# Two-layer trunk: feed-forwards around RWKV/differential-attention and NSA/mLSTM mixers

A Trainium2 kernel in Tile, and a series of changes to it. Each change is traced through the code, then its result is given.

Each of two layers runs a gated feed-forward, a mixer (`mix0` or `mix1`) and a second feed-forward over 512 tokens, with the 1024 features held as eight column blocks `self.x[k]`. Most weights arrive by DMA in `raw` tiles and are split into float32r high and low parts in the three-slot `wsp` pool, and `mm3` sums three products of the parts in a PSUM bank. PSUM tiles take their tags from `TURNS` in the feed-forwards and from `STREAMS0` or `STREAMS1` in the mixers. The squares of the blocks are summed in `self.acc`, from which `set_rstd` or `finish` computes the RMS factor. Tile orders engines by the recorded reads and writes of each tile, and a tile takes one of the slots that `BUFS` gives its name, or one slot by default.

## The inputs

The reference program's inputs, by name, type and shape:

~~~text
x: float32 [1, 512, 1024]
ffa_norm: float32 [2, 1024]
ffa_gate: float32 [2, 1024, 2816]
ffa_up: float32 [2, 1024, 2816]
ffa_down: float32 [2, 2816, 1024]
mix_norm: float32 [2, 1024]
ffb_norm: float32 [2, 1024]
ffb_gate: float32 [2, 1024, 2816]
ffb_up: float32 [2, 1024, 2816]
ffb_down: float32 [2, 2816, 1024]
ab_w_in: float32 [1, 1024, 3328]
ab_w_out: float32 [1, 1024, 1024]
diff_lam: float32 [1, 4, 64]
diff_subln: float32 [1, 128]
rwkv_mu: float32 [1, 1792]
rwkv_w0: float32 [1, 512]
rwkv_w2: float32 [1, 64, 512]
rwkv_a0: float32 [1, 512]
rwkv_a2: float32 [1, 64, 512]
rwkv_g2: float32 [1, 128, 512]
rwkv_kk: float32 [1, 512]
rwkv_ka: float32 [1, 512]
rwkv_rk: float32 [1, 8, 64]
rwkv_lnw: float32 [1, 512]
rwkv_lnb: float32 [1, 512]
cd_w_in: float32 [1, 1024, 2848]
cd_w_out: float32 [1, 1024, 1024]
nsa_pe_k: float32 [1, 32, 64]
nsa_w1_k: float32 [1, 2048, 256]
nsa_w2_k: float32 [1, 256, 64]
nsa_pe_v: float32 [1, 32, 64]
nsa_w1_v: float32 [1, 2048, 256]
nsa_w2_v: float32 [1, 256, 64]
mlstm_conv_w: float32 [1, 4, 512]
mlstm_conv_b: float32 [1, 512]
mlstm_ig_b: float32 [1, 4]
mlstm_fg_b: float32 [1, 4]
mlstm_norm: float32 [1, 512]
final_norm: float32 [1024]
~~~

## The kernel

This version passes the check below. Parts that the changes do not touch are left out, as marked.

~~~python
import math
from contextlib import ExitStack, contextmanager, nullcontext
import numpy as np
import concourse.bass as bass
import concourse.tile as tile
from concourse import mybir
F32 = mybir.dt.float32
FR = mybir.dt.float32r
BF = mybir.dt.bfloat16
AF = mybir.ActivationFunctionType
ALU = mybir.AluOpType
AX = mybir.AxisListType
P = 128
T = 512
NT = T // P
D = 1024
KD = D // P
DFF = 2816
NF = DFF // P
HF = NF // 2
EPS = 1e-6
NEG = -1e30
LC = 64
NCH = T // LC
EH = math.exp(-0.5)
N_CMP = 31
LEVELS = (2, 4, 8, 16)
def _rope(pos):
    inv = (10000.0 ** (-np.arange(0, 64, 2, dtype=np.float32) / 64)).astype(np.float32)
    ang = np.asarray(pos, np.float32)[:, None] * inv[None, :]
    ang = np.concatenate([ang, ang], axis=-1).astype(np.float32)
    sgn = np.concatenate([-np.ones(32, np.float32), np.ones(32, np.float32)])
    cos, sin = np.cos(ang).T, np.sin(ang).T
    return np.tile(cos, (2, 1)), np.tile(sin, (2, 1)), np.tile(sin * sgn[:, None], (2, 1))
def _pack(parts):
    cols, at = [], {}
    n = 0
    for name, a in parts:
        a = np.asarray(a, np.float32).reshape(P, -1)
        at[name] = (n, a.shape[1])
        n += a.shape[1]
        cols.append(a)
    return np.ascontiguousarray(np.concatenate(cols, axis=1)), at
def _constants():
# ... lines 45 to 55 left out
    rwkv = [
# ... lines 57 to 61 left out
        ("reset", np.tile((np.arange(T) % LC != 0), (P, 1))),
    ]
    end = 16 * np.arange(N_CMP) + 31
    ccos, csin, _ = _rope(end)
    tok = np.arange(NT)[None, :, None] * P + p[:, None, None]
    valid = np.zeros((P, NT, 32), bool)
    valid[:, :, :N_CMP] = end[None, None, :] <= tok
    nsa = [
        ("ccos", np.concatenate([ccos, np.zeros((P, 1))], axis=1)),
# ... lines 71 to 75 left out
CONST = _constants()
HALF = (slice(0, 64), slice(64, 128))
LAM0 = 0.8 - 0.6 * math.exp(-0.3 * 0)
H64 = lambda ap: ap.rearrange("p (c t) -> p c t", t=LC)
BUFS = {
    "": {"raw": 3, "wsp": 3, "tmp": 3},
    "ffn": {"xi": NT, "xn": 2, "g": 2, "u": 2, "hhi": HF, "hlo": HF},
    "m0": {"rkv": 4, "wag": 2, "tr": 4, "pc": 2, "AR": 2, "Sr0": 2, "Sr1": 2, "X": 3, "Y": 2, "w1": 2, "S": 7, "Sq": 2,
           "bonus": 1, "dq": 1, "dk": 1, "sm_m": 4, "sm_e": 2, "smT": 1, "z": 4, "ss": 2, "junk": 1},
    "m1": {"mqk": 4, "og": 4, "pair": 2, "mz": 3, "pe": 2, "pe_raw": 2, "nqs": 2, "nk": 2, "nkl": 2, "nv": 2, "ce": 2, "cst": 2, "nz": 3, "ethi": 2,
           "etlo": 2, "sm_m": 2, "sm_e": 5, "mvt": 1},
}
BANKS = {"mm": 2, "s": 2, "t": 2, "ov": 1, "ms": 1}
TURNS = ("mm", "s", "t", "ov", "mm", "s", "t", "ms")
STREAMS0 = {"mm": "mm", "pi": "s", "s": "t", "pc": "ov", "py": "ms", "aux": "ms"}
STREAMS1 = {"aux": "ms", **{n: n for n in BANKS}}
AHEAD = {"inv": 200, "chain": 700}
AHEAD1 = {"k": 20, "comp": 100, "head": 50}
ORDER0 = [("in", 0), ("prep", 0), ("in", 1), ("inv", 0), ("din", 0), ("in", 2), ("chain", 0), ("inv", 1), ("attn", 0),
          ("chain", 1), ("in", 3), ("inv", 2), ("chain", 2), ("din", 1), ("out", 0), ("attn", 1), ("din", 2), ("attn", 2),
          ("din", 3), ("inv", 3), ("attn", 3), ("out", 1), ("out", 2), ("chain", 3), ("out", 3)]
ORDER1 = [("v", 0), ("kvc", 0), ("k", 0), ("q", 0), ("q", 1), ("comp", 0), ("gates", 0), ("v", 1), ("q", 2),
          ("q", 3), ("og", 0), ("k", 1), ("nsa", 3), ("qk", 0), ("qk", 1), ("qk", 2), ("nsa", 2), ("og", 1), ("og", 2),
          ("qk", 3), ("og", 3), ("act", 0), ("val", 0), ("head", 0), ("nsa", 1), ("val", 1), ("head", 1), ("nsa", 0), ("val", 2),
          ("head", 2), ("val", 3), ("head", 3), ("outc", 0), ("outm", 0)]
OUT_LAST = ORDER1[-1][0]
SCALE_DVE = ((1, 1), (3, 1))
class Trunk:
    def __init__(self, ctx, tc, a):
        self.tc, self.nc, self.a = tc, tc.nc, a
        nc = self.nc
        pool = lambda name, bufs, **kw: ctx.enter_context(tc.tile_pool(name=name, bufs=bufs, **kw))
        self.cp = pool("cp", 1)
        self.xp = pool("xp", KD)
        self.xwp = pool("xwp", KD)
        self.raw = pool("raw", BUFS[""]["raw"])
        self.wsp = pool("wsp", BUFS[""]["wsp"])
        self.tmp = pool("tmp", BUFS[""]["tmp"])
        self.ps = pool("ps", 1, space=bass.MemoryType.PSUM)
        self.x, self.vecs = [None] * KD, {}
        self.xw = [None] * KD
        self.rstd = None
        self.table, self.looked_up = None, []
        self.norm_next = True
        arr, at = CONST["main"]
        main = self.cp.tile([P, arr.shape[1]], F32, name="c_main")
        self.main = lambda name: main[:, at[name][0]:at[name][0] + P]
        self.ident, self.ones, self.causal_t = self.main("ident"), self.main("ones"), self.main("causal_t")
        self.load_main = lambda c0, c1: nc.sync.dma_start(main[:, c0:c1], a["c_main"][:, c0:c1])
        self.eps = self.cp.tile([P, 1], F32, name="eps")
        nc.vector.memset(self.eps, EPS)
        self.identb = self.cp.tile([P, P], BF, name="identb")
        self.causal = self.cp.tile([P, 2 * P], BF, name="causal")
    @contextmanager
    def phase(self, name, streams):
        with self.tc.tile_pool(name=name, bufs=1, reuse_waits="tile") as pool:
            self.pool, self.streams, self.turn, self.bufs = pool, streams, 0, BUFS[name]
            yield pool
    def psum(self, stream="mm"):
        if isinstance(self.streams, dict):
            tag = self.streams[stream]
        elif stream == "aux":
            tag = TURNS[-1]
        else:
            tag = self.streams[self.turn % len(self.streams)]
            self.turn += 1
        return self.ps.tile([P, T], F32, name="ps", tag="ps_" + tag, bufs=BANKS[tag])
    def temp(self):
        return self.tmp.tile([P, T], F32, name="t", tag="t")
    def tile(self, name, shape=(P, T), dt=F32):
        return self.pool.tile(list(shape), dt, name=name, bufs=self.bufs.get(name, 1))
    def behind(self, ins, before):
        for b in before:
            self.tc.add_manual_dep(ins.ins, b.ins.name, mybir.DependencyInfo(
                mybir.DependencyClass.NoSync, mybir.DependencyReason.DATA), reason="table")
        return ins
    def act(self, *args, **kw):
        ins = self.nc.scalar.activation(*args, **kw)
        if self.table is not None:
            self.behind(ins, [self.table])
        self.looked_up.append(ins)
    def use_table(self, name):
        load = self.nc.scalar.preload_act_table_set(name)
        self.table = self.behind(load, self.looked_up)
        self.looked_up = []
    def log_exp_table(self):
        self.use_table("natural_log_exp_and_others")
    def load_const(self, pool, name):
        arr, at = CONST[name]
        t = pool.tile([P, arr.shape[1]], F32, name=f"c_{name}")
        self.nc.sync.dma_start(t, self.a[f"c_{name}"])
        return {k: t[:, o:o + n] for k, (o, n) in at.items()}, at
    def load_vectors(self, rows, dma):
        nc = self.nc
        total = sum(n for _, _, n in rows)
        vr = self.tile("vr", (total, P))
# ... lines 172 to 177 left out
        vecs = self.cp.tile([P, total], F32, name="vecs_" + rows[0][0])
# ... lines 179 to 183 left out
    def late_vectors(self):
# ... lines 185 to 201 left out
        ], self.nc.gpsimd.dma_start)
    def vec(self, name, i):
        return self.vecs[name][:, i:i + 1]
    def mm3(self, out, w, x, start, stop):
        mm = self.nc.tensor.matmul
        mm(out, w[0], x[0], start=start, stop=False)
        mm(out, w[0], x[1], start=False, stop=False)
        mm(out, w[1], x[0], start=False, stop=stop)
    def weights(self, srcs, shape):
        nc = self.nc
        n = shape[0] * shape[1]
        view = lambda t: t[:, :n].rearrange("p (k c) -> p k c", k=shape[0])
        raw = self.raw.tile([P, D], F32, name="wraw")
        if sum(src[1].shape[-1] * src[1].shape[0] for src in srcs) < shape[1] * P:
            nc.gpsimd.memset(raw, 0.0)
        for c, src, *r0 in srcs:
            r0 = r0[0] if r0 else 0
            nc.sync.dma_start(view(raw)[r0:r0 + src.shape[0], :, c:c + src.shape[-1]], src)
        hi = self.wsp.tile([P, D], FR, name="whi")
        lo = self.wsp.tile([P, D], FR, name="wlo")
        nc.scalar.activation(hi[:, :n], raw[:, :n], AF.Copy)
        nc.vector.tensor_sub(lo[:, :n], raw[:, :n], hi[:, :n].bitcast(F32))
        return view(hi), view(lo)
    def column_weights(self, w, *cols):
        if len(cols) == 1 and isinstance(cols[0], int):
            cols = ((0, cols[0], P),)
        return self.weights([(o, w[:, c:c + n].rearrange("(k p) c -> p k c", p=P)) for o, c, n in cols], (KD, P))
    def split_x(self, src, k, scale=None):
        nc = self.nc
        hi = self.xwp.tile([P, T], FR, name="xhi", tag="xhi")
        lo = self.xwp.tile([P, T], FR, name="xlo", tag="xlo")
        if scale is None:
            nc.scalar.activation(hi, src, AF.Copy)
            nc.vector.tensor_sub(lo, src, hi.bitcast(F32))
        else:
            nc.scalar.activation(hi, src, AF.Copy, scale=scale)
            nc.vector.scalar_tensor_tensor(lo, src, scale, hi.bitcast(F32), op0=ALU.mult, op1=ALU.subtract)
        return hi, lo
    def set_x(self, k, xt, norm=None):
        nc = self.nc
        self.x[k], self.norm_next = xt, norm is not None
        if norm is not None:
            self.xw[k] = self.split_x(xt, k, norm(k))
        self.add_square(k)
        if k == KD - 1 and norm is not None:
            self.set_rstd()
    def add_square(self, k):
        nc = self.nc
        sq = self.temp()
        nc.scalar.activation(sq, self.x[k], AF.Square)
        if k == 0:
            self.acc = sq
        else:
            (nc.gpsimd if self.norm_next else nc.vector).tensor_add(self.acc, self.acc, sq)
    def set_rstd(self):
        nc = self.nc
        p = self.psum("aux")
        with self.tc.high_priority(-20):
            nc.tensor.matmul(p, self.ones, self.acc, start=True, stop=True)
        s = self.temp()
        self.act(s, p, AF.Sqrt, bias=self.eps, scale=1.0 / D)
        self.rstd = self.cp.tile([P, T], F32, name="rstd")
        nc.vector.reciprocal(self.rstd, s)
    def load_x(self, norm, first=()):
        nc, a = self.nc, self.a
        self.load_main(0, P)
        xs = [self.tile("xi", (P, D)) for t in range(NT)]
        nc.sync.dma_start(xs[0], a["x"][0, :P, :])
        self.load_vectors([("ffa", a["ffa_norm"].rearrange("l (r p) -> (l r) p", p=P), 16)], nc.sync.dma_start)
        for t in range(1, NT):
            nc.sync.dma_start(xs[t], a["x"][0, t * P:(t + 1) * P, :])
        ps = [self.psum("mm" if k < KD - 1 else "aux") for k in range(KD)]
        for k, p in enumerate(ps):
            for t in range(NT):
                nc.tensor.transpose(p[:, t * P:(t + 1) * P], xs[t][:, k * P:(k + 1) * P], self.ident)
        def keep(k):
            self.x[k] = self.xp.tile([P, T], F32, name="x")
            nc.scalar.activation(self.x[k], ps[k], AF.Copy)
        self.ready = []
        for k, p in enumerate(ps):
            self.xw[k] = self.split_x(p, k, norm(k))
            if k < len(first):
                self.ready.append(self.column_weights(first[k], 0))
                keep(k)
        for k in range(len(first), KD):
            keep(k)
    def after_load(self):
        nc = self.nc
        self.load_main(P, 4 * P)
        for k in range(KD):
            self.add_square(k)
        self.set_rstd()
        nc.vector.tensor_copy(self.identb, self.ident)
        nc.vector.memset(self.causal[:, :P], 0.0)
        nc.vector.tensor_copy(self.causal[:, P:], self.main("causal"))
        self.late_vectors()
    def ffn(self, wg, wu, wd, norm, load=None, out=None):
        nc = self.nc
        with self.phase("ffn", TURNS if load is None else TURNS[:-1]):
            if load is not None:
                self.load_x(load, (wg, wu))
            for half in range(2):
                hs = []
                for i in range(HF):
                    ft = half * HF + i
                    ws = [self.ready.pop(0) if self.ready else self.column_weights(w, ft * P) for w in (wg, wu)]
                    pg, pu = self.psum(), self.psum()
                    cut = KD - 1 if ft == 0 else KD
                    for k0, k1 in ((0, cut), (cut, KD)):
                        for p, w in zip((pg, pu), ws):
                            for k in range(k0, k1):
                                self.mm3(p, (w[0][:, k], w[1][:, k]), self.xw[k], k == 0, k == KD - 1)
                    if self.rstd is None:
                        self.after_load()
                    g = self.tile("g")
                    nc.vector.tensor_mul(g, pg, self.rstd)
                    self.act(g, g, AF.Silu)
                    u = self.tile("u")
                    nc.vector.tensor_mul(u, pu, self.rstd)
                    nc.vector.tensor_mul(u, u, g)
                    hi, lo = self.tile("hhi", dt=FR), self.tile("hlo", dt=FR)
                    nc.scalar.activation(hi, u, AF.Copy)
                    nc.vector.tensor_sub(lo, u, hi.bitcast(F32))
                    hs.append((hi, lo))
                for dp in range(0, KD, 2):
                    pd = [self.psum(), self.psum()]
                    for i0 in range(0, HF, 4):
                        n = min(4, HF - i0)
                        r0 = (half * HF + i0) * P
                        w = self.weights([(0, wd[r0:r0 + n * P, dp * P:dp * P + 256].rearrange(
                            "(k p) c -> p k c", p=P))], (n, 256))
                        for j, p in enumerate(pd):
                            for i in range(n):
                                self.mm3(p, (w[0][:, i, j * P:j * P + P], w[1][:, i, j * P:j * P + P]), hs[i0 + i],
                                         i0 + i == 0, i0 + i == HF - 1)
                    for j, p in enumerate(pd):
                        x = self.x[dp + j]
                        nc.vector.scalar_tensor_tensor(x, p, 0.5, x, op0=ALU.mult, op1=ALU.add)
                        if half:
                            self.set_x(dp + j, x, norm)
                            if out is not None:
                                self.finish_part(dp + j)
            if out is not None:
                self.finish(out)
    def project(self, *cols):
        w = self.column_weights(self.w_in, *cols)
        p = self.psum("mm")
        for k in range(KD):
            self.mm3(p, (w[0][:, k], w[1][:, k]), self.xw[k], k == 0, k == KD - 1)
        return p
    def scaled(self, name, *cols, scale=None):
        p = self.project(*cols)
        t = self.tile(name) if name else self.temp()
        if scale is None:
            self.nc.vector.tensor_mul(t, p, self.rstd)
        else:
            self.nc.vector.scalar_tensor_tensor(t, p, scale, self.rstd, op0=ALU.mult, op1=ALU.mult)
        return t
    def out_project(self, w, rows, outs, last, norm, ring=None):
        nc = self.nc
        os_, ws = [], []
        if ring:
            ohi, olo = [self.tile(ring, (P, 2, T), FR).rearrange("p a t -> p (a t)") for _ in range(2)]
        else:
            ohi = self.wsp.tile([P, D], FR, name="whi")
            olo = self.wsp.tile([P, D], FR, name="wlo")
        for i, (r, o) in enumerate(zip(rows, outs)):
            hi, lo = ohi[:, i * T:(i + 1) * T], olo[:, i * T:(i + 1) * T]
            nc.scalar.activation(hi, o, AF.Copy)
# ... lines 371 to 375 left out
        for d in range(KD):
# ... lines 377 to 381 left out
            if last:
                self.set_x(d, x, norm)
    def out_project4(self, w, r0, rows, outs, parts, last, norm):
        nc = self.nc
        os_ = list(zip(*[sum(t, []) for t in parts]))
# ... lines 387 to 401 left out
    def rope(self, t, out):
        nc = self.nc
        sw = self.temp()
        for b in range(4):
            nc.sync.dma_start(sw[b * 32:b * 32 + 32, :], t[(b ^ 1) * 32:(b ^ 1) * 32 + 32, :])
        nc.vector.tensor_mul(sw, sw, self.trig["sin"])
        nc.vector.tensor_mul(out, t, self.trig["cos"])
        nc.vector.tensor_add(out, out, sw)
        return out
    def to_tokens(self, t, out, stream, rows=P):
        nc = self.nc
        p = self.psum(stream)
        for i in range(NT):
            nc.tensor.transpose(p[:, i * rows:(i + 1) * rows], t[:rows, i * P:(i + 1) * P], self.ident[:rows, :rows])
        nc.scalar.activation(out, p[:, :NT * rows].rearrange("p (a b) -> p a b", b=rows), AF.Copy)
        return out
    def to_columns(self, toks, stream):
        p = self.psum(stream)
        for i, t in enumerate(toks):
            self.nc.tensor.transpose(p[:, i * P:(i + 1) * P], t, self.ident)
        return p
    def softmax_rows(self, score, G, i, z):
# ... lines 424 to 434 left out
        m = self.tile("sm_m", (P, 4))
        nc.vector.tensor_reduce(m[:, :G], s[:, :G * n].rearrange("p (h t) -> p h t", t=n), AX.X, ALU.max, negate=True)
        e = self.tile("sm_e")
# ... lines 438 to 440 left out
    def transpose_rows(self, e, n, stream):
        nc = self.nc
        p = self.psum(stream)
        for j in range(n):
            nc.tensor.transpose(p[:, j * P:(j + 1) * P], e[:, j * P:(j + 1) * P], self.ident)
        t = self.tile("smT", (P, NT, P))
        nc.vector.tensor_copy(t[:, :n, :].rearrange("p a b -> p (a b)"), p[:, :n * P])
        return t
    def mix0(self, norm):
        a = self.a
        self.w_in, w_out = a["ab_w_in"][0], a["ab_w_out"][0]
        with self.phase("m0", STREAMS0):
# ... lines 453 to 456 left out
            self.dkl = [self.tile("dkl", (P, 2, T), FR)]
# ... lines 458 to 483 left out
    def shifted(self, c0, row, name):
        nc = self.nc
        p = self.project(c0)
        pr = self.tile("pr", (P, T + 1))
        nc.vector.memset(pr[:, 0:1], 0.0)
        nc.vector.tensor_mul(pr[:, 1:], p, self.rstd)
        t = self.temp()
        nc.scalar.activation(t, pr[:, :T], AF.Copy, scale=self.vec("mu", row))
        out = self.tile(name)
        nc.vector.scalar_tensor_tensor(out, pr[:, 1:], self.mu1[:, row:row + 1], t, op0=ALU.mult, op1=ALU.add)
        return out
    def rwkv_low(self):
        nc = self.nc
        self.mu1 = self.tile("mu1", (P, 14))
        nc.vector.tensor_scalar(self.mu1, self.vecs["mu"], -1.0, 1.0, op0=ALU.mult, op1=ALU.add)
        self.gneps = self.tile("gneps", (P, 2))
        nc.vector.memset(self.gneps[:, 0:1], 64e-5)
        nc.vector.memset(self.gneps[:, 1:2], 1e-12)
        wa = self.shifted(6 * T, 12, "wa")
        gl = self.shifted(6 * T + P, 13, "gl")
        self.act(wa[:64, :], wa[:64, :], AF.Tanh)
        self.act(gl, gl, AF.Sigmoid)
        return wa, gl
    def rwkv_in(self, hp):
        return {"in": [self.shifted((3 + i) * T + hp * P, 4 * i + hp, "rkv") for i in range(3)]}
    def rwkv_prep(self, hp, R, low):
# ... lines 510 to 515 left out
        wag = R["wag"] = self.tile("wag", (P, 2, P))
# ... lines 517 to 521 left out
        sig = self.tile("tr")
# ... lines 523 to 525 left out
        av = self.tile("tr")
# ... lines 527 to 529 left out
        s = self.tile("tr")
        nc.vector.tensor_tensor_scan(s, K0["reset"], sig, 0.0, ALU.mult, ALU.add)
        end = H64(s)[:, :, LC - 1:LC]
        pc = R["pc"] = self.tile("pc", (P, NCH))
        self.act(pc, end.rearrange("p c o -> p (c o)"), AF.Exp, scale=-EH)
        d = self.tile("tr")
        nc.vector.tensor_sub(H64(d), H64(s), end.to_broadcast([P, NCH, LC]))
        AR = R["AR"] = self.tile("AR", (P, NCH, P))
        BK = R["BK"] = self.tile("BK", (P, NCH, P))
# ... lines 539 to 563 left out
        bonus = R["bonus"] = self.tile("bonus")
        nc.vector.tensor_mul(bonus, p, v)
    def rwkv_inverse(self, R):
# ... lines 567 to 569 left out
        AR, BK = R["AR"], R["BK"]
# ... lines 571 to 574 left out
        for j in range(2):
            Sa.append(self.tile(f"Sa{j}", square))
            Sr.append(self.tile(f"Sr{j}", square))
# ... lines 578 to 587 left out
        A, X, Y = [self.tile(n, square) for n in "AXY"]
# ... lines 589 to 593 left out
        def products(lhs, rhs):
            p = self.psum("pi")
            for c in range(NCH):
                for h in HALF:
                    mm(p[h, c * LC:(c + 1) * LC], lhs[h, c, :], rhs[h, c, :], start=True, stop=True)
            return H64(p)
        for li in range(len(LEVELS)):
            yield
            p = products(A, X)
            W = self.tile("W", square)
            nc.vector.tensor_mul(W, p, bc(K0["lev"][:, li * LC:(li + 1) * LC]))
            p = products(Y, W)
            X2, Y2 = self.tile("X", square), self.tile("Y", square)
            nc.vector.tensor_add(X2, X, p)
            nc.vector.transpose(flat(Y2), flat(X2))
            X, Y = X2, Y2
# ... lines 610 to 612 left out
        Q = self.tile("W", square)[:, :, :32]
# ... lines 614 to 626 left out
    def rwkv_chain(self, hp, R, low):
# ... lines 628 to 633 left out
        BT = self.tile("BT", (P, NCH, P))
# ... lines 635 to 639 left out
        UV = self.tile("UV", (P, NCH, P))
        vs = self.tile("BV").rearrange("p (m o t) -> p m o t", o=2, t=LC)
# ... lines 642 to 657 left out
        BV = self.tile("BV")
        nc.scalar.activation(BV, p, AF.Copy)
        S, Ss = None, []
        for c in range(NCH):
            w1 = BV[:, c * LC:(c + 1) * LC]
            if S is not None:
# ... lines 664 to 666 left out
                w2 = self.tile("w1", (P, LC))
# ... lines 668 to 674 left out
            if c < NCH - 1:
# ... lines 676 to 678 left out
                S2 = self.tile("S", (P, LC))
# ... lines 680 to 682 left out
                else:
                    sd = self.tile("Sq", (P, LC))
# ... lines 685 to 687 left out
                S = S2
# ... lines 689 to 697 left out
        y, q = self.tile("BV"), self.tile("W", (P, NCH, LC)).rearrange("p c x -> p (c x)")
# ... lines 699 to 711 left out
        out = self.tile("ob")
        nc.vector.tensor_mul(out, p, y)
        return out
    def diff_lambda(self):
# ... lines 716 to 719 left out
        ls = self.tile("ls", (P, 2))
# ... lines 721 to 723 left out
        self.nlam = self.tile("nlam", (P, 1))
        nc.vector.tensor_sub(self.nlam, ls[:, 1:2], ls[:, 0:1])
        nc.vector.tensor_scalar(self.nlam, self.nlam, -LAM0, None, op0=ALU.add)
        self.sub8 = self.tile("sub8", (P, 1))
        nc.vector.tensor_scalar(self.sub8, self.vec("subln", 0), 1.0 - LAM0, None, op0=ALU.mult)
    def diff_in(self, h):
# ... lines 730 to 732 left out
        q = self.tile("dq", (P, 2, T), FR)
# ... lines 734 to 738 left out
        k, kl = self.tile("dk", (P, 2, T), FR), self.dkl[0]
# ... lines 740 to 743 left out
        v = self.to_tokens(self.scaled(None, 2 * T + h * P), self.tile("vtok", (P, NT, P)), "s")
        return q, k, kl, v
    def diff_attend(self, q, k, kl, v):
        nc = self.nc
        mm = nc.tensor.matmul
        on = self.tile("on", (P, NT, P))
        for i in range(NT):
            n = (i + 1) * P
            z = self.tile("z", (P, 2))
            def score(c):
                def emit(out, j, start, stop):
                    mm(out, q[:, c, i * P:n], k[:, c, :n], start=start, stop=False)
                    mm(out, q[:, c, i * P:n], kl[:, c, :n], start=False, stop=stop)
                return emit
# ... lines 758 to 767 left out
            ss = self.tile("ss", (P, 1))
# ... lines 769 to 773 left out
        out = self.tile("oa")
        nc.vector.tensor_scalar(out, p, self.sub8, None, op0=ALU.mult)
        return out
    def mix1(self, norm):
        a = self.a
        self.w_in, w_out = a["cd_w_in"][0], a["cd_w_out"][0]
        with self.phase("m1", STREAMS1):
            self.k1, _ = self.load_const(self.pool, "nsa")
            self.trig, _ = self.load_const(self.pool, "rope")
            N, M = {"q": self.tile("nq", (P, 4, T))}, {}
            N["out"], N["blk"] = self.tile("oc", (P, 4, T)), self.tile("blk", (P, 4, P))
            self.nc.gpsimd.memset(N["blk"], 0.0)
            for step, i in ORDER1:
                with self.tc.high_priority(AHEAD1[step]) if AHEAD1.get(step) else nullcontext():
                    self.mix1_step(step, i, N, M, w_out, norm)
    def mix1_step(self, step, i, N, M, w_out, norm):
# ... lines 790 to 821 left out
        elif step == "outm":
            parts = [self.halves(self.tile("pair", (P, 2, T), FR)) for _ in range(2)], [[self.tile("mqk", dt=FR)] for _ in range(4)]
            self.out_project4(w_out, T, P, [M["om", k] for k in range(4)], parts, OUT_LAST == step, norm)
        else:
            parts = [[self.halves(self.tile(n, shape, FR)) for _ in range(2)]
                     for n, shape in (("nv", (P, NT, 2, 2, 64)), ("nk", (P, 2, T)))]
            self.out_project4(w_out, 0, 64, [N["out"][:, k] for k in range(4)], parts, OUT_LAST == step, norm)
    def halves(self, t):
        names = " ".join("abcd"[:len(t.shape) - 1])
        t = t.rearrange(f"p {names} -> p ({names})")
        return [t[:, :T], t[:, T:]]
    def mix1_gates(self):
        nc, a = self.nc, self.a
        g = self.scaled(None, (0, 1280, 24), (32, 2328, 4), (64, 2332, 4))
        bias = self.tile("gbias", (P, 1))
# ... lines 837 to 839 left out
        gt = self.to_tokens(g, self.tile("gt", (P, NT, 24)), "s", rows=24)
        li, lf = self.temp()[:4, :], self.temp()[:4, :]
        y, b = self.tile("pm", (P, T + 3))[:4, :T], self.tile("dm")[:4, :]
        m = self.tile("fm", (4, T))
# ... lines 844 to 855 left out
        ccol = self.to_tokens(li, self.tile("ccol", (P, NT, 4)), "s", rows=4)
        mcol = self.to_tokens(b, self.tile("mcol", (P, NT, 4)), "s", rows=4)
        self.act(mcol, mcol, AF.Exp, scale=-1.0)
        return gt, m, ccol, mcol
    def mlstm_in(self, i):
        nc = self.nc
        p = self.project(1304 + i * P)
        pr = self.tile("pm", (P, T + 3))
        nc.vector.memset(pr[:, :3], 0.0)
        nc.vector.tensor_mul(pr[:, 3:], p, self.rstd)
        t = self.tile("mqk")
        nc.scalar.activation(t, pr[:, :T], AF.Identity, scale=self.vec("cw", i), bias=self.vec("cb", i))
        for j in range(1, 4):
            nc.vector.scalar_tensor_tensor(t, pr[:, j:j + T], self.vec("cw", 4 * j + i), t, op0=ALU.mult, op1=ALU.add)
        return t
    def mlstm_values(self, h):
        v = self.scaled(None, 1816 + h * P)
        vt = self.tile("mvt", (P, NT, P + 1))
        self.nc.vector.memset(vt[:, :, P:], 1.0)
        self.to_tokens(v, vt[:, :, :P], "ms")
        return vt
    def mlstm_head(self, h, gates, qk, vt, og):
        nc = self.nc
        mm = nc.tensor.matmul
        _, m, ccol, mcol = gates
        rows, other = HALF[h % 2], HALF[1 - h % 2]
        q, k = qk[h // 2][rows], qk[2 + h // 2][rows]
        ks = self.tile("nqs", (P, 4, P), FR).rearrange("p h q -> p (h q)")
        qh, ql = self.tile("mqh", dt=FR), self.tile("mql", dt=FR)
        nc.scalar.activation(ks[rows], k, AF.Copy)
        nc.vector.tensor_sub(ks[other], k, ks[rows].bitcast(F32))
        for r in (rows, other):
            nc.scalar.activation(qh[r], q, AF.Copy)
            nc.vector.tensor_sub(ql[r], q, qh[rows].bitcast(F32))
        p = self.psum("ms")
        mm(p, self.ident[:4, h:h + 1].to_broadcast([4, P]), m, start=True, stop=True)
        pm = self.tile("pm", (P, T + 3))[:, :T]
        nc.scalar.activation(pm, p, AF.Copy)
        dm = self.tile("dm")
        nc.vector.tensor_sub(dm.rearrange("p (a b) -> p a b", b=P), pm.rearrange("p (a b) -> p a b", b=P),
                             self.causal_t[:, None, :].to_broadcast([P, NT, P]))
        ws = []
        for r in range(NT):
            s0 = r * P
            if r % 2 == 0:
                pair = self.tile("pair", (P, 2, T))
            w = pair[:, r % 2]
            c = ccol[:, r, h:h + 1]
            self.act(w[:, s0:s0 + P], dm[:, s0:s0 + P], AF.Exp, bias=c, scale=-1.0)
            if r < NT - 1:
                self.act(w[:, s0 + P:], pm[:, s0 + P:], AF.Exp, bias=c, scale=-1.0)
            p = self.psum("ms")
            mm(p[:, s0:], ks[:, s0:s0 + P], qh[:, s0:], start=True, stop=False)
            mm(p[:, s0:], ks[:, s0:s0 + P], ql[:, s0:], start=False, stop=True)
            nc.vector.scalar_tensor_tensor(w[:, s0:], p[:, s0:], 0.125, w[:, s0:], op0=ALU.mult, op1=ALU.mult)
            ws.append(w)
        hn = self.tile("hn", (P, NT, P))
        z = self.tile("mz", (P, 2, NT))
        for s in range(NT):
            p = self.psum("ms")
            for r in range(s + 1):
                mm(p[:, :P + 1], ws[r][:, s * P:(s + 1) * P], vt[:, r, :], start=r == 0, stop=r == s)
            zs = z[:, 0, s:s + 1]
            nc.scalar.activation(zs, p[:, P:P + 1], AF.Abs)
            nc.vector.tensor_max(zs, zs, mcol[:, s, h:h + 1])
            nc.vector.reciprocal(zs, zs)
            nc.vector.tensor_scalar(hn[:, s, :], p[:, :P], zs, None, op0=ALU.mult)
            nc.scalar.activation(p[:, :P], hn[:, s, :], AF.Square, accum_out=z[:, 1, s:s + 1])
        self.act(z[:, 1, :], z[:, 1, :], AF.Ln, bias=self.eps, scale=1.0 / P)
        self.act(z[:, 1, :], z[:, 1, :], AF.Exp, scale=-0.5)
        nc.vector.tensor_mul(hn, hn, z[:, 1, :][:, :, None].to_broadcast([P, NT, P]))
        p = self.to_columns([hn[:, s, :] for s in range(NT)], "ms")
        nc.vector.scalar_tensor_tensor(og, p, self.vec("mn", h), og, op0=ALU.mult, op1=ALU.mult)
        return og
    def compress(self, zts, buf):
        nc, a = self.nc, self.a
        zs = buf.rearrange("p (w m g n) -> p w m g n", w=2, m=16, g=2)
        w1 = []
        for w_, (zt, side) in enumerate(zip(zts, "kv")):
            z2 = self.tile("pair", (P, 2, T))
# ... lines 936 to 939 left out
            pe = self.tile("pe", (P, 16))
            pr = self.tile("pe_raw", (16, P))
            nc.sync.dma_start(pr, a[f"nsa_pe_{side}"][0].rearrange("(m o) d -> m (o d)", o=2))
            p = self.psum("ms")
            nc.tensor.transpose(p[:, :16], pr, self.ident[:16, :16])
            nc.vector.tensor_copy(pe, p[:, :16])
            for m in range(16):
                nc.vector.tensor_scalar(zs[:, w_, m, :, :N_CMP], z2[:, :, 2 * m:2 * m + 16 * (N_CMP - 1) + 1:16],
                                        pe[:, m:m + 1], None, op0=ALU.add)
            w1.append(a[f"nsa_w1_{side}"][0].rearrange("(m p) c -> p m c", p=P))
        ph = self.psum("ov")
        for m0 in range(0, 16, 4):
            ws = []
            for w_ in range(2):
                ws.append(self.tile("nkl", (P, 2, T)).rearrange("p g t -> p (g t)").rearrange("p (m c) -> p m c", m=4))
# ... lines 955 to 959 left out
        both = self.tile("hn", (P, NT, P)).rearrange("p a b -> p (a b)")
        hx, hr = both[:, :2 * P], both[:, 2 * P:]
        nc.scalar.activation(hx, ph[:, :2 * P], AF.Copy)
        nc.scalar.activation(hr, ph[:, :2 * P], AF.Square)
        nc.vector.tensor_scalar(hr, hr, 0.044715, 1.0, op0=ALU.mult, op1=ALU.add)
        nc.vector.tensor_mul(hr, hr, hx)
        nc.vector.tensor_scalar(hr, hr, -40.0, None, op0=ALU.max)
        self.act(hr, hr, AF.Exp, scale=-2.0 * math.sqrt(2.0 / math.pi))
        nc.vector.tensor_scalar(hr, hr, 1.0, None, op0=ALU.add)
        nc.vector.reciprocal(hr, hr)
        nc.vector.tensor_mul(hr, hr, hx)
        p = self.psum("ms")
        for i in range(2):
            nc.tensor.transpose(p[:, i * P:(i + 1) * P], hr[:, i * P:(i + 1) * P], self.ident)
        hid = self.tile("mvt", (P, NT, P + 1)).rearrange("p a b -> p (a b)")[:, :256].rearrange("p (i w c) -> p i w c", i=2, w=2)
        nc.vector.tensor_copy(hid.rearrange("p i w c -> p (i w c)"), p[:, :2 * P])
        return hid
    def nsa_compress(self, N):
        nc, a = self.nc, self.a
        mm = nc.tensor.matmul
        w2 = self.tile("dm").rearrange("p (i w d) -> p i w d", i=2, w=4)
        nc.sync.dma_start(w2[:, :, 0, :], a["nsa_w2_k"][0].rearrange("(i p) d -> p i d", p=P))
        nc.sync.dma_start(w2[:, :, 2, :], a["nsa_w2_v"][0].rearrange("(i p) d -> p i d", p=P))
        nc.vector.tensor_scalar(w2[:, :, 1, :32], w2[:, :, 0, 32:], -1.0, None, op0=ALU.mult)
        nc.vector.tensor_copy(w2[:, :, 1, 32:], w2[:, :, 0, :32])
        hid = N["c"][:, :, 0]
        p = self.psum("ms")
        for w_ in range(2):
            for g in range(2):
                for i in range(2):
                    mm(p[64 * g:64 * g + 64, w_ * 32:w_ * 32 + N_CMP], w2[:, i, w_, :], hid[:, i, g * 32:g * 32 + N_CMP],
                       start=i == 0, stop=i == 1)
        kcmp = self.tile("kcmp", (P, 2, N_CMP))
        nc.vector.tensor_mul(kcmp[:, 0, :], p[:, :N_CMP], self.k1["ccos"][:, :N_CMP])
        nc.vector.tensor_mul(kcmp[:, 1, :], p[:, 32:32 + N_CMP], self.k1["csin"][:, :N_CMP])
        nc.vector.tensor_add(kcmp[:, 0, :], kcmp[:, 0, :], kcmp[:, 1, :])
        hid = N["c"][:, :, 1]
        p = self.psum("ms")
        for h in range(4):
            for g in range(2):
                for i in range(2):
                    mm(p[32 * h:32 * h + N_CMP, g * 64:g * 64 + 64], hid[:, i, g * 32:g * 32 + N_CMP], w2[:, i, 2, :],
                       start=i == 0, stop=i == 1, tile_position=(0, 32 * h))
        vcmp = self.tile("vcmp", (P, 2, 2, 64), FR)
        nc.vector.memset(vcmp.bitcast(F32), 0.0)
        for h in range(4):
            r = slice(32 * h, 32 * h + N_CMP)
            self.stack_parts(vcmp[r], p[r, :P].rearrange("p (g e) -> p g e", g=2))
        N["kcmp"], N["vcmp"] = kcmp, vcmp
    def stack_parts(self, out, p):
        self.nc.scalar.activation(out[..., 0, :], p, AF.Copy)
        self.nc.vector.tensor_sub(out[..., 1, :], p, out[..., 0, :].bitcast(F32))
    def split_rows(self, p, name, shape):
        hi, lo = [self.tile(name + n, shape, FR) for n in ("hi", "lo")]
        self.nc.scalar.activation(hi, p, AF.Copy)
        self.nc.vector.tensor_sub(lo, p, hi.bitcast(F32))
        return hi, lo
    def nsa_values(self, t):
        p = self.psum("t")
        for i in range(NT):
            self.nc.tensor.transpose(p[:, i * P:(i + 1) * P], t[:, i * P:(i + 1) * P], self.ident)
        v = self.tile("nv", (P, NT, 2, 2, 64), FR)
        self.stack_parts(v, p.rearrange("p (a g d) -> p a g d", a=NT, g=2))
        return v
    def nsa_keys(self, t):
# ... lines 1025 to 1028 left out
        k, lo = self.tile("nk", (P, 2, T), FR), self.tile("nkl", (P, 2, T), FR)
# ... lines 1030 to 1036 left out
    def nsa_queries(self, N, i, g):
        nc = self.nc
        q = N["q"][HALF[g], :, i * P:(i + 1) * P]
        out = self.tile("nqs", (P, 4, P), FR)
        nc.scalar.activation(out[HALF[g]], q, AF.Copy)
        nc.vector.tensor_sub(out[HALF[1 - g]], q, out[HALF[g]].bitcast(F32))
        return out
# ... lines 1044 to 1059 left out
    def nsa_selected(self, N, b, i, g, q, po):
# ... lines 1061 to 1065 left out
        G = max(1, NT // (i + 1))
        es = []
        for h in range(0, 4, G):
            hh = 4 * g + h
            z = self.tile("nz", (P, 4))[:, :G]
            def score(out, j, start, stop):
                mm(out, q[:, h + j, :], k[:, g, :n], start=start, stop=False)
                mm(out, q[:, h + j, :], kl[:, g, :n], start=False, stop=stop)
# ... lines 1074 to 1090 left out
    def nsa_compressed(self, N, i):
# ... lines 1092 to 1096 left out
        e = self.tile("ce", (P, 8, N_CMP))
        bc = lambda t, n=8: t[:, i * 32:i * 32 + N_CMP][:, None, :].to_broadcast([P, n, N_CMP])
        for g in range(2):
            p = self.psum("s")
            p3 = p[:, :P].rearrange("p (h n) -> p h n", n=32)
            for h in range(4):
                mm(p3[:, h, :N_CMP], q[HALF[g], h, cols], kcmp[HALF[g], 0, :], start=True, stop=True)
            nc.vector.tensor_add(e[:, 4 * g:4 * g + 4], p3[:, :, :N_CMP], bc(self.k1["cadd"], 4))
        st = self.tile("cst", (P, 2, 8))
        nc.vector.tensor_reduce(st[:, 0, :], e, AX.X, ALU.max)
        nc.vector.tensor_sub(e, e, st[:, 0, :][:, :, None].to_broadcast([P, 8, N_CMP]))
        self.act(e, e, AF.Exp)
        nc.vector.tensor_reduce(st[:, 1, :], e, AX.X, ALU.add)
        nc.vector.reciprocal(st[:, 1, :], st[:, 1, :])
        nc.vector.tensor_mul(st[:, 1, :], st[:, 1, :], gi[:, :, 0])
        nc.vector.tensor_mul(e, e, bc(self.k1["cmul"]))
        parts = []
        for g in range(2):
            flat = blk.rearrange("p h n -> p (h n)")
            diag = bass.AP(tensor=flat.tensor, offset=flat.offset, ap=[flat.ap[0], [P + 32, 4], [1, N_CMP]])
            nc.vector.tensor_mul(diag, e[:, 4 * g:4 * g + 4],
                                 st[:, 1, 4 * g:4 * g + 4][:, :, None].to_broadcast([P, 4, N_CMP]))
            p = self.psum("t")
            for h in range(4):
                nc.tensor.transpose(p[:, h * P:(h + 1) * P], blk[:, h, :], self.ident)
            parts.append(self.split_rows(p, "et", (P, T)))
        return parts
    def finish_part(self, k):
        nc = self.nc
        if k == 0:
            self.xo = self.tile("xo", (P, NT, D))
        xn = self.tile("xn")
        nc.scalar.activation(xn, self.x[k], AF.Copy, scale=self.vec("fin", k))
        p = self.psum()
        for t in range(NT):
            nc.tensor.transpose(p[:, t * P:(t + 1) * P], xn[:, t * P:(t + 1) * P], self.ident)
        nc.vector.tensor_copy(self.xo[:, :, k * P:(k + 1) * P], p.rearrange("p (t f) -> p t f", t=NT))
    def finish(self, out):
        nc = self.nc
        p = self.psum("aux")
        for t in range(NT):
            nc.tensor.matmul(p[:, t:t + 1], self.acc[:, t * P:(t + 1) * P], self.ones[:, :1], start=True, stop=True)
        r = self.tile("fr", (P, NT))
        self.act(r, p[:, :NT], AF.Sqrt, bias=self.eps, scale=1.0 / D)
        nc.vector.reciprocal(r, r)
        for t in range(NT):
            xt = self.xo[:, t, :]
            if t == 2:
                nc.scalar.activation(xt, xt, AF.Copy, scale=r[:, t:t + 1])
            else:
                nc.vector.tensor_scalar(xt, xt, r[:, t:t + 1], None, op0=ALU.mult)
            nc.sync.dma_start(out[0, t * P:(t + 1) * P, :], xt)
def tile_trunk(tc, a, out):
    with ExitStack() as ctx:
        tr = Trunk(ctx, tc, a)
        norm = lambda name, layer: (lambda k: tr.vec(name, KD * layer + k))
        for layer in range(2):
            tr.ffn(a["ffa_gate"][layer], a["ffa_up"][layer], a["ffa_down"][layer], norm("mix", layer),
                   norm("ffa", 0) if layer == 0 else None)
            (tr.mix0, tr.mix1)[layer](norm("ffb", layer))
            tr.ffn(a["ffb_gate"][layer], a["ffb_up"][layer], a["ffb_down"][layer], norm("ffa", 1) if layer == 0 else None,
                   out=out if layer == 1 else None)
_INS = ['x', 'ffa_norm', 'ffa_gate', 'ffa_up', 'ffa_down', 'mix_norm', 'ffb_norm', 'ffb_gate', 'ffb_up', 'ffb_down',
        'ab_w_in', 'ab_w_out', 'diff_lam', 'diff_subln',
# ... lines 1161 to 1163 left out
_OUTS = [((1, 512, 1024), 'float32')]
def kernel(**inputs):
# ... lines 1166 to 1168 left out
    from concourse.bass_utils import run_bass_kernel_spmd as _run
    nc = _bacc.Bacc("TRN2", target_bir_lowering=False, num_devices=1)
    arrays, aps = {}, {}
    given = {name: np.ascontiguousarray(inputs[name]) for name in _INS}
    given.update({f"c_{name}": arr for name, (arr, _) in CONST.items()})
    for name, a in given.items():
        arrays[f"in_{name}_dram"] = a
        aps[name] = nc.dram_tensor(f"in_{name}_dram", a.shape, _mybir.dt.from_np(a.dtype), kind="ExternalInput").ap()
    (shape, dtype), = _OUTS
    out = nc.dram_tensor("out_0_dram", shape, _mybir.dt.from_np(np.dtype(dtype)), kind="ExternalOutput").ap()
# ... lines 1179 to 1183 left out
~~~

## The check

Each version is built for the chip and then run in the instruction-level simulator with its race detector on. The run must end, and the outputs must be finite and agree with the reference within bounds. A version can fail by a data race (a PSUM bank conflict among them), a semaphore race, a deadlock, NaN or inf, wrong values, a read of memory that it has not written, or a refusal by the build. The simulator fills memory that was never written with NaN and refuses most reads of bytes that still belong to an earlier tile. Tile gives a tile its slot at its first write; tiles of one tag take their slots in the order in which the code first writes them, while other ready work may be reordered; a deadlock over slots is found when the kernel is built.

## Change 1, to the kernel above

~~~diff
--- before.py
+++ after.py
@@ -79,7 +79,7 @@
 H64 = lambda ap: ap.rearrange("p (c t) -> p c t", t=LC)
 BUFS = {
     "": {"raw": 3, "wsp": 3, "tmp": 3},
-    "ffn": {"xi": NT, "xn": 2, "g": 2, "u": 2, "hhi": HF, "hlo": HF},
+    "ffn": {"xi": NT, "xn": 2, "fr": 2, "g": 2, "u": 2, "hhi": HF, "hlo": HF},
     "m0": {"rkv": 4, "wag": 2, "tr": 4, "pc": 2, "AR": 2, "Sr0": 2, "Sr1": 2, "X": 3, "Y": 2, "w1": 2, "S": 7, "Sq": 2,
            "bonus": 1, "dq": 1, "dk": 1, "sm_m": 4, "sm_e": 2, "smT": 1, "z": 4, "ss": 2, "junk": 1},
     "m1": {"mqk": 4, "og": 4, "pair": 2, "mz": 3, "pe": 2, "pe_raw": 2, "nqs": 2, "nk": 2, "nkl": 2, "nv": 2, "ce": 2, "cst": 2, "nz": 3, "ethi": 2,
@@ -276,7 +276,10 @@
                 nc.tensor.transpose(p[:, t * P:(t + 1) * P], xs[t][:, k * P:(k + 1) * P], self.ident)
         def keep(k):
             self.x[k] = self.xp.tile([P, T], F32, name="x")
-            nc.scalar.activation(self.x[k], ps[k], AF.Copy)
+            if k % 2:
+                nc.vector.tensor_copy(self.x[k], ps[k])
+            else:
+                nc.scalar.activation(self.x[k], ps[k], AF.Copy)
         self.ready = []
         for k, p in enumerate(ps):
             self.xw[k] = self.split_x(p, k, norm(k))
@@ -324,6 +327,9 @@
                     nc.vector.tensor_sub(lo, u, hi.bitcast(F32))
                     hs.append((hi, lo))
                 for dp in range(0, KD, 2):
+                    if out is not None and half and dp == KD - 2:
+                        self.last_down(wd, dp, hs, out)
+                        continue
                     pd = [self.psum(), self.psum()]
                     for i0 in range(0, HF, 4):
                         n = min(4, HF - i0)
@@ -340,9 +346,29 @@
                         if half:
                             self.set_x(dp + j, x, norm)
                             if out is not None:
-                                self.finish_part(dp + j)
-            if out is not None:
-                self.finish(out)
+                                self.finish_part(dp + j, range(NT))
+    def last_down(self, wd, dp, hs, out):
+        nc = self.nc
+        ws = []
+        for i0 in range(0, HF, 4):
+            n = min(4, HF - i0)
+            r0 = (HF + i0) * P
+            ws.append(self.weights([(0, wd[r0:r0 + n * P, dp * P:dp * P + 256].rearrange("(k p) c -> p k c", p=P))], (n, 256)))
+        for th in range(2):
+            cols, tiles = slice(256 * th, 256 * th + 256), range(2 * th, 2 * th + 2)
+            pd = [self.psum()[:, :256] for _ in range(2)]
+            for i in range(HF):
+                w, h = ws[i // 4], [t[:, cols] for t in hs[i]]
+                for j, p in enumerate(pd):
+                    self.mm3(p, (w[0][:, i % 4, j * P:j * P + P], w[1][:, i % 4, j * P:j * P + P]), h, i == 0, i == HF - 1)
+            for j, p in enumerate(pd):
+                x = self.x[dp + j][:, cols]
+                nc.vector.scalar_tensor_tensor(x, p, 0.5, x, op0=ALU.mult, op1=ALU.add)
+                sq = self.temp()[:, :256]
+                nc.scalar.activation(sq, x, AF.Square)
+                nc.vector.tensor_add(self.acc[:, cols], self.acc[:, cols], sq)
+                self.finish_part(dp + j, tiles)
+            self.finish(out, tiles)
     def project(self, *cols):
         w = self.column_weights(self.w_in, *cols)
         p = self.psum("mm")
@@ -1121,30 +1147,33 @@
                 nc.tensor.transpose(p[:, h * P:(h + 1) * P], blk[:, h, :], self.ident)
             parts.append(self.split_rows(p, "et", (P, T)))
         return parts
-    def finish_part(self, k):
+    def finish_part(self, k, tiles):
         nc = self.nc
         if k == 0:
             self.xo = self.tile("xo", (P, NT, D))
         xn = self.tile("xn")
-        nc.scalar.activation(xn, self.x[k], AF.Copy, scale=self.vec("fin", k))
+        cols = slice(tiles[0] * P, (tiles[-1] + 1) * P)
+        nc.scalar.activation(xn[:, cols], self.x[k][:, cols], AF.Copy, scale=self.vec("fin", k))
         p = self.psum()
-        for t in range(NT):
+        for t in tiles:
             nc.tensor.transpose(p[:, t * P:(t + 1) * P], xn[:, t * P:(t + 1) * P], self.ident)
-        nc.vector.tensor_copy(self.xo[:, :, k * P:(k + 1) * P], p.rearrange("p (t f) -> p t f", t=NT))
-    def finish(self, out):
+        nc.vector.tensor_copy(self.xo[:, tiles[0]:tiles[-1] + 1, k * P:(k + 1) * P],
+                              p[:, cols].rearrange("p (t f) -> p t f", f=P))
+    def finish(self, out, tiles):
         nc = self.nc
         p = self.psum("aux")
-        for t in range(NT):
-            nc.tensor.matmul(p[:, t:t + 1], self.acc[:, t * P:(t + 1) * P], self.ones[:, :1], start=True, stop=True)
-        r = self.tile("fr", (P, NT))
-        self.act(r, p[:, :NT], AF.Sqrt, bias=self.eps, scale=1.0 / D)
+        n = len(tiles)
+        for i, t in enumerate(tiles):
+            nc.tensor.matmul(p[:, i:i + 1], self.acc[:, t * P:(t + 1) * P], self.ones[:, :1], start=True, stop=True)
+        r = self.tile("fr", (P, NT))[:, :n]
+        self.act(r, p[:, :n], AF.Sqrt, bias=self.eps, scale=1.0 / D)
         nc.vector.reciprocal(r, r)
-        for t in range(NT):
+        for i, t in enumerate(tiles):
             xt = self.xo[:, t, :]
-            if t == 2:
-                nc.scalar.activation(xt, xt, AF.Copy, scale=r[:, t:t + 1])
+            if i % 2:
+                nc.scalar.activation(xt, xt, AF.Copy, scale=r[:, i:i + 1])
             else:
-                nc.vector.tensor_scalar(xt, xt, r[:, t:t + 1], None, op0=ALU.mult)
+                nc.vector.tensor_scalar(xt, xt, r[:, i:i + 1], None, op0=ALU.mult)
             nc.sync.dma_start(out[0, t * P:(t + 1) * P, :], xt)
 def tile_trunk(tc, a, out):
     with ExitStack() as ctx:
~~~

The change splits the last pair of output column blocks into two token halves in `last_down`, calling `finish_part` and `finish` per half, and alternates engines in `keep`. Two things are to be checked: whether the three weight pairs held across both halves fit the `wsp` slots, and whether `self.acc` and `self.xo` hold every column block of a half before `finish` reads them.

`HF` is 11, so `for i0 in range(0, HF, 4)` in `last_down` runs for 0, 4 and 8 and takes three `whi` and three `wlo` tiles. `wsp` has 3 slots for each name. Their earlier holders are read only by their own splits and by matmuls of earlier blocks, which depend on nothing in `last_down`, and no further weights are taken before both halves are done. Three pairs fit exactly.

For `dp` 0, 2 and 4, `set_x` and `finish_part(dp + j, range(NT))` cover blocks 0 to 5 for all four token tiles. With `th` 0, `cols` is 0:256 and `tiles` is 0 and 1. Blocks 6 and 7 are added to `self.acc[:, cols]` and copied into `self.xo` before `self.finish(out, tiles)`, and Tile orders these reads behind the writes. With `th` 1 the same happens on 256:512. `self.acc` keeps one of three `t` slots, while each `sq` uses another and frees it at its add. Each `finish` therefore sees eight blocks, and the two calls store all four tiles of `out`.

Verdict: it passes the check.

Result: the version passed the check.

## Change 2, to the kernel above

~~~diff
--- before.py
+++ after.py
@@ -987,7 +987,7 @@
         for w_ in range(2):
             for g in range(2):
                 for i in range(2):
-                    mm(p[64 * g:64 * g + 64, w_ * 32:w_ * 32 + N_CMP], w2[:, i, w_, :], hid[:, i, g * 32:g * 32 + N_CMP],
+                    mm(p[64 * g:64 * g + 64, w_ * 32:w_ * 32 + N_CMP], w2[:, i, w_, :], hid[:, i, g * N_CMP:(g + 1) * N_CMP],
                        start=i == 0, stop=i == 1)
         kcmp = self.tile("kcmp", (P, 2, N_CMP))
         nc.vector.tensor_mul(kcmp[:, 0, :], p[:, :N_CMP], self.k1["ccos"][:, :N_CMP])
~~~

The change makes the key-side matmuls in `nsa_compress` step through `hid` by `N_CMP` columns per group instead of 32. Two things are to be checked: whether group 1's compressed blocks in `hid` start at column `N_CMP`, as `compress` lays them out, and whether the `g * 32` slices left in the value-side matmuls agree with the same layout.

`compress` returns 256 columns through `.rearrange("p (i w c) -> p i w c", i=2, w=2)`, so each side has 64 columns per `i` for two groups, a pitch of 32. The writes to `zs` fill `:N_CMP`, 31 blocks per group. Group 0 therefore has its blocks in columns 0 to 30, column 31 is padding, and group 1 has its blocks in 32 to 62. The new slice for `g` = 0 is still 0:31, but for `g` = 1 it is 31:62: the padding, then blocks 0 to 29. Block 30 of group 1 is not read here.

The value-side matmuls read `hid[:, i, g * 32:g * 32 + N_CMP]`, columns 32 to 62 for group 1, in the same layout. In `kcmp`, entry n of group 1, for n from 1 on, now carries the key of block n − 1, rotated by the `ccos` and `csin` column of block n, while `vcmp` row n holds the value of block n. The weights that `nsa_compressed` makes for group 1 then come from the scores of other blocks. The slice ends at 62 of 64 and the copy into `hid` writes all 256 columns, so nothing is refused, and the output has wrong values.

Verdict: it gives wrong values.

Result: the version gave wrong values.

~~~text
output 0 (1, 512, 1024): relative error 4.575e-01 (under 2e-2 is asked for); farthest at (0, 185, 322): 16.623416900634766 for -11.187826156616211
~~~

## Change 3, to the kernel above

~~~diff
--- before.py
+++ after.py
@@ -884,7 +884,7 @@
         qh, ql = self.tile("mqh", dt=FR), self.tile("mql", dt=FR)
         nc.scalar.activation(ks[rows], k, AF.Copy)
         nc.vector.tensor_sub(ks[other], k, ks[rows].bitcast(F32))
-        for r in (rows, other):
+        for r in HALF:
             nc.scalar.activation(qh[r], q, AF.Copy)
             nc.vector.tensor_sub(ql[r], q, qh[rows].bitcast(F32))
         p = self.psum("ms")
~~~

The change makes the loop that splits `q` into `qh` and `ql` in `mlstm_head` visit the partition halves in the fixed order of `HALF`. Two things are to be checked: whether both halves of `qh` and `ql` still receive the values that the matmuls against `ks` need, and whether `qh[rows]` is written before every `tensor_sub` that reads it, for odd `h` too.

`ks` holds rounded `k` in `rows` and its remainder in `other`. The two matmuls over 128 partitions need rounded `q` in both halves of `qh`, and `q` minus `qh[rows]` in both halves of `ql`. The loop still names each half once. For even `h`, `rows` is `HALF[0]`, so the order is unchanged and both halves are right.

For `h` = 1, `rows` is `slice(64, 128)`. The first trip has `r` = `slice(0, 64)`: the activation writes `qh[0:64]`, which gives the tile its slot, and then `nc.vector.tensor_sub(ql[r], q, qh[rows].bitcast(F32))` reads `qh[64:128]`. Only the second trip writes that half, so no earlier write of this tile stands behind the read.

`mqh` has no entry in `BUFS["m1"]` and so one slot. `ORDER1` runs head 0 first, so partitions 64 to 127 still belong to head 0's `mqh`, and the simulator refuses the read. On a chip, `ql[0:64]` would keep a difference from head 0's query.

Verdict: it reads memory that it has not written, or goes out of bounds.

Result: the version read memory that it had not written, or went out of bounds.

~~~text
RuntimeError: Attempt to read data for sbuf tensor mqh_13616 (id: 1932) accessed memory that's potentially conflicting with
  - mqh_13217 (line 146, 
~~~

## Change 4, on top of change 1

~~~diff
--- before.py
+++ after.py
@@ -252,11 +252,11 @@
         if k == 0:
             self.acc = sq
         else:
-            (nc.gpsimd if self.norm_next else nc.vector).tensor_add(self.acc, self.acc, sq)
+            (nc.gpsimd if self.norm_next and self.rstd is not None else nc.vector).tensor_add(self.acc, self.acc, sq)
     def set_rstd(self):
         nc = self.nc
         p = self.psum("aux")
-        with self.tc.high_priority(-20):
+        with self.tc.high_priority(-70):
             nc.tensor.matmul(p, self.ones, self.acc, start=True, stop=True)
         s = self.temp()
         self.act(s, p, AF.Sqrt, bias=self.eps, scale=1.0 / D)
@@ -904,15 +904,8 @@
         nc = self.nc
         mm = nc.tensor.matmul
         _, m, ccol, mcol = gates
-        rows, other = HALF[h % 2], HALF[1 - h % 2]
+        rows = HALF[h % 2]
         q, k = qk[h // 2][rows], qk[2 + h // 2][rows]
-        ks = self.tile("nqs", (P, 4, P), FR).rearrange("p h q -> p (h q)")
-        qh, ql = self.tile("mqh", dt=FR), self.tile("mql", dt=FR)
-        nc.scalar.activation(ks[rows], k, AF.Copy)
-        nc.vector.tensor_sub(ks[other], k, ks[rows].bitcast(F32))
-        for r in (rows, other):
-            nc.scalar.activation(qh[r], q, AF.Copy)
-            nc.vector.tensor_sub(ql[r], q, qh[rows].bitcast(F32))
         p = self.psum("ms")
         mm(p, self.ident[:4, h:h + 1].to_broadcast([4, P]), m, start=True, stop=True)
         pm = self.tile("pm", (P, T + 3))[:, :T]
@@ -931,8 +924,7 @@
             if r < NT - 1:
                 self.act(w[:, s0 + P:], pm[:, s0 + P:], AF.Exp, bias=c, scale=-1.0)
             p = self.psum("ms")
-            mm(p[:, s0:], ks[:, s0:s0 + P], qh[:, s0:], start=True, stop=False)
-            mm(p[:, s0:], ks[:, s0:s0 + P], ql[:, s0:], start=False, stop=True)
+            mm(p[:, s0:], k[:, s0:s0 + P], q[:, s0:], start=True, stop=True)
             nc.vector.scalar_tensor_tensor(w[:, s0:], p[:, s0:], 0.125, w[:, s0:], op0=ALU.mult, op1=ALU.mult)
             ws.append(w)
         hn = self.tile("hn", (P, NT, P))
@@ -946,7 +938,8 @@
             nc.vector.tensor_max(zs, zs, mcol[:, s, h:h + 1])
             nc.vector.reciprocal(zs, zs)
             nc.vector.tensor_scalar(hn[:, s, :], p[:, :P], zs, None, op0=ALU.mult)
-            nc.scalar.activation(p[:, :P], hn[:, s, :], AF.Square, accum_out=z[:, 1, s:s + 1])
+            junk = self.tile("junk", (P, P))
+            nc.scalar.activation(junk, hn[:, s, :], AF.Square, accum_out=z[:, 1, s:s + 1])
         self.act(z[:, 1, :], z[:, 1, :], AF.Ln, bias=self.eps, scale=1.0 / P)
         self.act(z[:, 1, :], z[:, 1, :], AF.Exp, scale=-0.5)
         nc.vector.tensor_mul(hn, hn, z[:, 1, :][:, :, None].to_broadcast([P, NT, P]))
~~~

The change has `mlstm_head` multiply unsplit `k` and `q` in one matmul, sends the squares to a `junk` tile, and adjusts the first norm's engine and the priority in `set_rstd`. Two things are to be checked: whether the single matmul over the partitions in `rows` gives the full score accurately, and whether `junk`, with its default slot count, gets a free slot for every write.

`ks` held rounded `k` and its remainder, and `qh` and `ql` the two parts of `q`, so the removed pair of matmuls summed four products whose total is k·q over 64 partitions. `k` and `q` are slices of F32 `mqk` tiles, both taken with the same `rows`, so they start together at partition 0 or 64. `nsa_compressed` multiplies F32 operands on `HALF[g]` in the same way. The new matmul has `start=True, stop=True`, writes `p[:, s0:]`, at most 512 columns and one bank, and that range is what is read back. The score is complete.

`junk` has one slot through `self.bufs.get(name, 1)`. Each head writes it four times and nothing reads it, so its release waits only on its own activation; each later write waits for that activation to finish and then gets the slot. Its 512 bytes per partition replace 4 KiB of `mqh` and `mql`.

While `self.rstd` is None, the adds to `self.acc` go to `nc.vector`. The matmul in `set_rstd` still reads `self.acc` behind them, and its priority alters only the choice among ready work.

Verdict: it passes the check.

Result: the version passed the check.

## Change 5, on top of change 1

~~~diff
--- before.py
+++ after.py
@@ -252,11 +252,11 @@
         if k == 0:
             self.acc = sq
         else:
-            (nc.gpsimd if self.norm_next else nc.vector).tensor_add(self.acc, self.acc, sq)
+            (nc.gpsimd if self.norm_next and self.rstd is not None else nc.vector).tensor_add(self.acc, self.acc, sq)
     def set_rstd(self):
         nc = self.nc
         p = self.psum("aux")
-        with self.tc.high_priority(-20):
+        with self.tc.high_priority(-70):
             nc.tensor.matmul(p, self.ones, self.acc, start=True, stop=True)
         s = self.temp()
         self.act(s, p, AF.Sqrt, bias=self.eps, scale=1.0 / D)
@@ -276,10 +276,7 @@
                 nc.tensor.transpose(p[:, t * P:(t + 1) * P], xs[t][:, k * P:(k + 1) * P], self.ident)
         def keep(k):
             self.x[k] = self.xp.tile([P, T], F32, name="x")
-            if k % 2:
-                nc.vector.tensor_copy(self.x[k], ps[k])
-            else:
-                nc.scalar.activation(self.x[k], ps[k], AF.Copy)
+            nc.scalar.activation(self.x[k], ps[k], AF.Copy)
         self.ready = []
         for k, p in enumerate(ps):
             self.xw[k] = self.split_x(p, k, norm(k))
@@ -327,9 +324,6 @@
                     nc.vector.tensor_sub(lo, u, hi.bitcast(F32))
                     hs.append((hi, lo))
                 for dp in range(0, KD, 2):
-                    if out is not None and half and dp == KD - 2:
-                        self.last_down(wd, dp, hs, out)
-                        continue
                     pd = [self.psum(), self.psum()]
                     for i0 in range(0, HF, 4):
                         n = min(4, HF - i0)
~~~

The change returns `keep` to the scalar engine, drops the branch into `last_down`, and adjusts the first norm's engine and the priority in `set_rstd`. Two things are to be checked: whether the `self.acc` adds now on `nc.vector` all precede the matmul in `set_rstd`, and whether `finish` is still called for every token tile so that `out` is fully written.

`after_load` calls `add_square` for all eight `k`, then `set_rstd`. While `self.rstd` is None, the seven adds go to `nc.vector`, each writing `self.acc`, and the matmul in `set_rstd` reads `self.acc`. Tile records that dependency whichever engine adds, and the priority of −70 cannot pull the matmul ahead of its operand. The first norm stands.

In the version it starts from, `tile_trunk` hands `out` only to the last `tr.ffn`. There `out` goes on to `self.last_down(wd, dp, hs, out)`, which calls `self.finish(out, tiles)` for each token half. `finish` issues `nc.sync.dma_start(out[0, t * P:(t + 1) * P, :], xt)`.

With the branch gone, `dp` = 6 takes the ordinary path. `set_x` and `finish_part(dp + j, range(NT))` fill `self.acc` and `self.xo` for all eight blocks, but what remains in `ffn` only tests `out is not None` and passes it nowhere. `last_down` has lost its call, `finish` runs for none of the four token tiles, and all 512 × 1024 elements of `out` stay unwritten, which the simulator holds as NaN.

Verdict: it produces NaN or inf.

Result: the version produced NaN or inf.

~~~text
output 0 (1, 512, 1024): relative error nan (under 2e-2 is asked for); farthest at (0, 0, 0): nan for 2.692821741104126; 524288 of 524288 elements are not finite
~~~
